# A change to a kernel

A Trainium2 kernel in Tile. Each change is traced through the code before it is run; then its result is given, and at the end why.

## The inputs

From the reference program:

~~~python
D_MODEL = 1024
BATCH = 1
SEQ = 128
DEPTH = 2
DEC_BATCH = 1
DEC_SEQ = 1024
PAST_LEN = 128
GRID_W = 64
EPS = 1e-6
ROPE_BASE = 10000.0
BLOCK = 128
NEG_INF = -1e30
D_RNN = 1024
RNN_BLOCKS = 8
RNN_BW = D_RNN // RNN_BLOCKS
CONV_W = 4
CONV_LEFT = (CONV_W - 1) // 2
LRU_C = 8.0
MLA_HEADS = 8
MLA_NOPE = 64
MLA_ROPE = 32
MLA_V = 64
Q_LORA = 384
KV_LORA = 256
MLA_WIDTH = MLA_HEADS * MLA_V
SWA_HEADS = 8
SWA_KV_HEADS = 2
SWA_GROUPS = SWA_HEADS // SWA_KV_HEADS
SWA_HD = 64
WINDOW = 128
SWA_WIDTH = SWA_HEADS * SWA_HD
N_BRANCH = 3
D_IN = (2 * D_RNN + Q_LORA + KV_LORA + MLA_ROPE + MLA_WIDTH
        + SWA_HEADS * SWA_HD + 2 * SWA_KV_HEADS * SWA_HD + SWA_WIDTH + N_BRANCH * D_MODEL)
kernel_name = "hybrid_flow_backbone_step"
~~~

The reference program's inputs, by name, type and shape:

~~~text
x_prompt: float32 [1, 128, 1024]
x_sample: float32 [1, 1024, 1024]
cache_mla_ckv: float32 [1, 2, 128, 256]
cache_mla_krope: float32 [1, 2, 128, 32]
cache_swa_k: float32 [1, 2, 128, 2, 64]
cache_swa_v: float32 [1, 2, 128, 2, 64]
state_rglru: float32 [1, 2, 2, 1024]
c: float32 [1, 1024]
c_ctx: float32 [1024]
w_mod: float32 [2, 1024, 3072]
b_mod: float32 [2, 3072]
g_norm: float32 [2, 1024]
w_in: float32 [2, 1024, 7584]
conv_w: float32 [2, 4, 1024]
conv_b: float32 [2, 1024]
lru_wa: float32 [2, 2, 8, 128, 128]
lru_ba: float32 [2, 2, 1024]
lru_wi: float32 [2, 2, 8, 128, 128]
lru_bi: float32 [2, 2, 1024]
lru_lam: float32 [2, 2, 1024]
mla_q_norm: float32 [2, 384]
mla_w_uq: float32 [2, 384, 768]
mla_kv_norm: float32 [2, 256]
mla_w_ukv: float32 [2, 256, 1024]
swa_sink: float32 [2, 8]
w_br_rnn: float32 [2, 1024, 1024]
w_br_mla: float32 [2, 512, 1024]
w_br_swa: float32 [2, 512, 1024]
w_out: float32 [2, 1024, 1024]
final_norm: float32 [1024]
~~~

## The kernel

This version passes the check below. Parts that the changes do not touch are left out, as marked.

~~~python
from contextlib import ExitStack
import numpy as np
import concourse.bass as bass
import concourse.tile as tile
from concourse import mybir
from concourse.masks import make_identity
F32 = mybir.dt.float32
F32R = mybir.dt.float32r
ACT = mybir.ActivationFunctionType
ALU = mybir.AluOpType
AX = mybir.AxisListType
PSUM = bass.MemoryType.PSUM
DRAM = bass.MemoryType.DRAM
P = 128
D = 1024
KT = 8
T = 1152
NL = 1024
NT = 9
CH = 384
NCH = 3
# ... lines 22 to 28 left out
RF = (0,) * 5 + (2,) + (1,) * 11 + (6,)
# ... lines 30 to 35 left out
def _backbone(ctx, tc, nc, a, depth):
    def pool(name, bufs=1, side="left", space=None, stack=ctx):
        kw = {} if space is None else {"space": space}
        if space is None:
            kw["side"] = side
        return stack.enter_context(tc.tile_pool(name=name, bufs=bufs, reuse_waits="tile", **kw))
    base = pool("base")
    wp = pool("wp", bufs=2)
    dr = pool("dr", space=DRAM)
    psd = pool("psd", bufs=2, space=PSUM)
    def f(x):
        return x.bitcast(F32)
    def split(hi, lo, src, hi_eng="act", lo_eng="dve"):
        if hi_eng == "act":
            nc.scalar.copy(out=hi, in_=src)
        elif hi_eng == "dve":
            nc.vector.tensor_copy(out=hi, in_=src)
        else:
            nc.gpsimd.tensor_copy(out=hi, in_=src)
        eng = nc.vector if lo_eng == "dve" else nc.gpsimd
        eng.tensor_tensor(out=lo, in0=src, in1=f(hi), op=ALU.subtract)
    def wload(src, nk, n, nm, lo_eng="pool", fp=None):
        raw = wp.tile([P, 8, P], F32, tag="wr", name=f"wr_{nm}")
        wq, t = (wp, "w") if fp is None else (fp, "f")
        hi = wq.tile([P, 8, P], F32R, tag=t + "h", name=f"wh_{nm}")
        lo = wq.tile([P, 8, P], F32R, tag=t + "l", name=f"wl_{nm}")
        def view(t):
            return t.rearrange("p k n -> p (k n)")[:, 0:nk * n].rearrange("p (k n) -> p k n", k=nk)
        raw, hi, lo = view(raw), view(hi), view(lo)
        nc.sync.dma_start(out=raw, in_=src)
        split(hi, lo, raw, "act", lo_eng)
        return hi, lo
    def mm3(ps, terms):
        n = 0
        last = 3 * len(terms) - 1
        for (ah, al), (bh, bl) in terms:
            for x, y in ((ah, bh), (ah, bl), (al, bh)):
                nc.tensor.matmul(ps, x, y, start=n == 0, stop=n == last)
                n += 1
    ident = base.tile([P, P], F32, name="ident")
    make_identity(nc, ident)
    ident_r = base.tile([P, P], F32R, name="ident_r")
    nc.vector.tensor_copy(out=ident_r, in_=ident)
    ones = base.tile([P, P], F32, name="ones")
    nc.vector.memset(ones, 1.0)
    eps_t = base.tile([P, 1], F32, name="eps_t")
    nc.vector.memset(eps_t, EPS)
    tiny_t = base.tile([P, 1], F32, name="tiny_t")
    nc.vector.memset(tiny_t, float(2.0 ** -100))
    mhalf = base.tile([P, 1], F32, name="mhalf")
    nc.vector.memset(mhalf, -0.5)
    e_t = base.tile([P, 16], F32, name="e_t")
# ... lines 88 to 90 left out
    mask = base.tile([P, 2, P], F32R, name="mask")
    nc.vector.tensor_copy(out=mask, in_=mask_f)
    fn = base.tile([P, 8], F32, name="fn")
    nc.sync.dma_start(out=fn, in_=a["fnorm"])
    rg = base.tile([P, depth, 2, 8], F32, name="rg")
    cond = base.tile([P, 8, 2], F32, name="cond")
    nc.sync.dma_start(out=cond, in_=a["cond"])
# ... lines 98 to 118 stand in the diff
                    st["ps"] = psd.tile([P, 512], F32, tag="d", name=f"mod{l}_{c}")
# ... lines 120 to 125 stand in the diff
                    return
                mr = base.tile([4, 512], F32, tag="mr", name=f"mr{l}_{c}", bufs=1)
                nc.scalar.copy(out=mr, in_=ps[0:4, :])
                ps = psd.tile([P, 512], F32, tag="d", name=f"modT{l}_{c}")
                for i in range(4):
                    nc.tensor.transpose(ps[:, 4 * i:4 * i + 4], mr[:, i * P:(i + 1) * P], ident[0:4, 0:4])
                mo = base.tile([P, 4, 4], F32, tag="mo", name=f"mo{l}_{c}", bufs=2)
                nc.vector.tensor_copy(out=mo, in_=ps[:, 0:16].rearrange("p (a b) -> p a b", b=4))
                nc.vector.tensor_tensor(
                    out=mo[:, :, 0:2], in0=mo[:, :, 0:2],
                    in1=sv[:, V_BMOD + 4 * c:V_BMOD + 4 * c + 4].unsqueeze(2).to_broadcast([P, 4, 2]), op=ALU.add)
                nc.vector.tensor_tensor(out=mod[:, 4 * c:4 * c + 4], in0=mo[:, :, 0:2], in1=mo[:, :, 2:4], op=ALU.add)
                if c == 3:
                    nc.vector.scalar_tensor_tensor(
                        out=ga, in0=mod[:, 8:16, :], scalar=1.0,
                        in1=sv[:, V_G:V_G + 8].unsqueeze(2).to_broadcast([P, 8, 2]), op0=ALU.add, op1=ALU.mult)
            return setup, [piece]
        def decay():
            lam = sv[:, V_LAM:V_LAM + 16]
            na = base.tile([P, 16], F32, tag="sp", name=f"na{l}", bufs=6)
            nc.vector.scalar_tensor_tensor(out=na, in0=lam, scalar=-1.0, in1=lam, op0=ALU.mult, op1=ALU.min)
            ex = base.tile([P, 16], F32, tag="sp", name=f"ex{l}", bufs=6)
            nc.gpsimd.tensor_tensor(out=ex, in0=e_t, in1=na, op=ALU.pow)
            den = base.tile([P, 16], F32, tag="sp", name=f"den{l}", bufs=6)
            nc.vector.tensor_scalar(out=den, in0=ex, scalar1=2.0, scalar2=None, op0=ALU.add)
            nc.vector.reciprocal(out=den, in_=den)
            s = base.tile([P, 16], F32, tag="sp", name=f"s{l}", bufs=6)
            nc.vector.tensor_tensor(out=s, in0=ex, in1=den, op=ALU.mult)
            s2 = base.tile([P, 16], F32, tag="sp", name=f"s2{l}", bufs=6)
            nc.vector.tensor_tensor(out=s2, in0=s, in1=s, op=ALU.mult)
            acc = base.tile([P, 16], F32, tag="sp", name=f"acc{l}", bufs=6)
            nc.vector.memset(acc, 1.0 / 17.0)
            for n in (15, 13, 11, 9, 7, 5, 3, 1):
                nc.vector.tensor_tensor(out=acc, in0=acc, in1=s2, op=ALU.mult)
                nc.vector.tensor_scalar(out=acc, in0=acc, scalar1=1.0 / n, scalar2=None, op0=ALU.add)
            nc.vector.tensor_tensor(out=acc, in0=acc, in1=s, op=ALU.mult)
            ng = base.tile([P, 16], F32, tag="sp", name=f"ng{l}", bufs=6)
# ... lines 163 to 169 stand in the diff
            nxt = None
            for j, pc in enumerate(pieces):
                if j == 0 and i + 1 < len(units):
                    nxt = units[i + 1][0]()
                pc(w)
                yield
            w = nxt
    def segs(c):
        if c < 2:
            return ((0, CH, 0),)
        return ((0, NL - 2 * CH, 0), (NL - 2 * CH, CH, 1))
    def rstd_of(sp, pp, ptag, xt, nm):
        acc = sp.tile([P, CH], F32, tag="ssa", name=f"ssa{nm}")
        for k in range(KT):
            if k == 0:
                nc.scalar.activation(out=acc, in_=xt[:, 0], func=ACT.Square)
                continue
            sq = sp.tile([P, CH], F32, tag="sq", name=f"sq{nm}_{k}", bufs=2)
            nc.scalar.activation(out=sq, in_=xt[:, k], func=ACT.Square)
            nc.vector.tensor_tensor(out=acc, in0=acc, in1=sq, op=ALU.add)
        ps = pp.tile([P, 512], F32, tag=ptag, name=f"ss{nm}")
        r3 = sp.tile([P, 3], F32, tag="r3", name=f"r3{nm}", bufs=2)
        for i in range(3):
            nc.tensor.matmul(ps[:, i:i + 1], acc[:, i * P:(i + 1) * P], ones[:, 0:1], start=True, stop=True)
        nc.vector.tensor_scalar(out=r3, in0=ps[:, 0:3], scalar1=1.0 / D, scalar2=EPS, op0=ALU.mult, op1=ALU.add)
        nc.gpsimd.tensor_tensor(out=r3, in0=r3, in1=mhalf.to_broadcast([P, 3]), op=ALU.pow)
        dg = sp.tile([P, 3, P], F32, tag="dg", name=f"dg{nm}")
        for i in range(3):
            nc.vector.tensor_scalar(out=dg[:, i], in0=ident, scalar1=r3[:, i:i + 1], scalar2=None, op0=ALU.mult)
        ps = pp.tile([P, 512], F32, tag=ptag, name=f"rb{nm}")
        for i in range(3):
            nc.tensor.matmul(ps[:, i * P:(i + 1) * P], ones, dg[:, i], start=True, stop=True)
# ... lines 202 to 231 stand in the diff
        yr_d = [dr.tile([P, T], F32, name=f"yr{l}_{m}") for m in range(8)]
        gm_d = [dr.tile([P, T], F32, name=f"gm{l}_{m}") for m in range(4)]
        gs_d = dr.tile([P, 4, T], F32, name=f"gs{l}")
        sg_d = [dr.tile([P, T], F32, name=f"sg{l}_{m}") for m in range(24)]
        u_d = [dr.tile([P, T], F32, name=f"u{l}_{m}") for m in range(8)]
# ... lines 237 to 241 left out
        ym_d = [dr.tile([P, T], F32, name=f"ym{l}_{m}") for m in range(4)]
        ys_d = dr.tile([P, 4, T], F32, name=f"ys{l}")
        def hchunk(k, c):
            return H[c][0][:, k], H[c][1][:, k]
        def htok(k, t):
            c, o = t // 3, (t % 3) * P
            return H[c][0][:, k, o:o + P], H[c][1][:, k, o:o + P]
        def in_unit(tag, m, evac, fp=None):
            def setup():
                return wload(a["w_fm"][l, m], KT, P, f"in{l}_{m}", fp=fp)
            def piece(c, w):
                wh, wl = w
                ps = psr.tile([P, 512], F32, tag=tag, name=f"in{l}_{m}_{c}")
                mm3(ps[:, 0:CH], [((wh[:, k], wl[:, k]), hchunk(k, c)) for k in range(KT)])
                evac(c, ps[:, 0:CH])
            return setup, [lambda w, c=c: piece(c, w) for c in range(NCH)]
        with ExitStack() as rst:
            rp = pool(f"rnn{l}", stack=rst)
            tp = pool(f"tm{l}", stack=rst)
            fp = pool(f"fw{l}", bufs=2, stack=rst)
            ep = pool(f"ev{l}", bufs=2, stack=rst)
            psr = pool(f"psr{l}", bufs=3, space=PSUM, stack=rst)
# ... lines 264 to 272 left out
            def rnn_units(ft):
# ... lines 274 to 298 left out
                def gate(d, g, c, w):
# ... lines 300 to 309 left out
                    nc.scalar.activation(out=dst[:, c0:c1], in_=ps[:, 0:c1 - c0], func=ACT.Sigmoid,
                                         bias=sv[:, vb + 8 * d + ft:vb + 8 * d + ft + 1])
# ... lines 312 to 315 left out
                def scan():
# ... lines 317 to 331 left out
                    for d in range(2):
                        nc.vector.tensor_tensor(out=ii[d], in0=ii[d], in1=tt[d], op=ALU.mult)
                        for s0, s1, ctxp in ((0, NL, False), (CTX, CTX + P, True)):
# ... lines 335 to 337 left out
                            init = 0.0 if ctxp else sv[:, V_H0 + 8 * d + ft:V_H0 + 8 * d + ft + 1]
# ... lines 339 to 348 left out
            def tm_unit(gi, evac):
                off, n = TM[gi]
                def setup():
                    wh = tp.tile([P, KT, 384], F32R, tag="twh", name=f"twh{l}_{gi}")
                    wl = tp.tile([P, KT, 384], F32R, tag="twl", name=f"twl{l}_{gi}")
                    for q in range(4):
                        raw = wp.tile([P, 8, P], F32, tag="wr", name=f"twr{l}_{gi}_{q}")
                        raw = raw.rearrange("p a b -> p (a b)")[:, 0:2 * n].rearrange("p (k n) -> p k n", k=2)
                        nc.sync.dma_start(out=raw, in_=a["w_tm"][l, :, 2 * q:2 * q + 2, off:off + n])
                        split(wh[:, 2 * q:2 * q + 2, 0:n], wl[:, 2 * q:2 * q + 2, 0:n], raw, "act", "pool")
                    return wh, wl
                def piece(t, w):
                    wh, wl = w
                    ps = psr.tile([P, 512], F32, tag="b", name=f"tm{l}_{gi}_{t}")
                    mm3(ps[:, 0:n], [(htok(k, t), (wh[:, k, 0:n], wl[:, k, 0:n])) for k in range(KT)])
                    evac(t, ps[:, 0:n])
# ... lines 365 to 385 left out
            def rope_rows(ps, nb, t, ct, st, out, nm):
                b3 = ps.rearrange("p (b e) -> p b e", e=64)
                o3 = out.rearrange("p (b e) -> p b e", e=64)
                tmp = ep.tile([P, 256], F32, tag="rt", name=f"rt{nm}")
# ... lines 390 to 392 left out
                for j in range(4):
                    i = j ^ 1
                    sbc = rope[:, t, st, 16 * j:16 * j + 16].unsqueeze(1).to_broadcast([P, nb, 16])
                    nc.vector.tensor_tensor(out=o3[:, :, 16 * j:16 * j + 16], in0=b3[:, :, 16 * i:16 * i + 16],
                                            in1=sbc, op=ALU.mult)
                nc.gpsimd.tensor_tensor(out=out, in0=out, in1=tmp[:, 0:nb * 64], op=ALU.add)
            def ev_qs(half):
                def go(t, ps):
# ... lines 401 to 404 left out
                    else:
                        nc.scalar.activation(out=o[:, 0:256], in_=ps, func=ACT.Copy, scale=0.125)
# ... lines 407 to 424 left out
                return go
            def ev_sig(dst):
                def go(c, ps):
                    o = ep.tile([P, 384], F32, tag="eo", name="osg")
                    nc.scalar.activation(out=o, in_=ps, func=ACT.Sigmoid)
# ... lines 430 to 438 stand in the diff
                if i < 4:
                    fill.append(in_unit("b", 16 + i, ev_silu(gm_d[i]), fp))
# ... lines 441 to 454 stand in the diff
                for _ in R:
                    pass
        hst.close()
        def merge(pp, tag, sp, name, nk, wsrc, ys, br, first, whole, store):
            def unit(m):
                r = {}
                def setup():
                    return wload(wsrc[m], nk, P, f"{name}{l}_{m}")
                def load(tag, src, c):
                    if not whole:
                        t = sp.tile([P, CH], F32, tag=tag, name=f"{tag}{name}{l}_{m}_{c}")
                        nc.sync.dma_start(out=t, in_=src[:, c * CH:(c + 1) * CH])
                        return t
                    if c == 0:
                        r[tag] = sp.tile([P, T], F32, tag=tag, name=f"{tag}{name}{l}_{m}", bufs=2)
                        nc.sync.dma_start(out=r[tag], in_=src)
                    return r[tag][:, c * CH:(c + 1) * CH]
                def piece(c, w):
                    wh, wl = w
                    cs = slice(c * CH, (c + 1) * CH)
                    sg = load("msg", sg_d[8 * br + m], c)
                    uo = None if first else load("muo", u_d[m], c)
                    ps = pp.tile([P, 512], F32, tag=tag, name=f"mg{name}{l}_{m}_{c}")
                    mm3(ps[:, 0:CH], [((wh[:, k], wl[:, k]), (ys[k][0][:, cs], ys[k][1][:, cs])) for k in range(nk)])
                    nc.vector.tensor_tensor(out=sg, in0=ps[:, 0:CH], in1=sg, op=ALU.mult)
                    if not first:
                        nc.gpsimd.tensor_tensor(out=sg, in0=sg, in1=uo, op=ALU.add)
                    if store is not None:
                        store(m, c, cs, sg)
                    elif not whole:
                        nc.sync.dma_start(out=u_d[m][:, cs], in_=sg)
                    elif c == NCH - 1:
                        nc.sync.dma_start(out=u_d[m], in_=r["msg"])
                return setup, [lambda w, c=c: piece(c, w) for c in range(NCH)]
            return stream([unit(m) for m in range(8)])
        with ExitStack() as ast:
            mp = pool(f"mla{l}", side="right", stack=ast)
            mst = ExitStack()
            yp = pool(f"yrp{l}", stack=mst)
            sp = pool(f"yrs{l}", bufs=3, stack=mst)
            ps6 = pool(f"ps6{l}", bufs=4, space=PSUM, stack=mst)
            ys = []
            for k in range(8):
                raw = sp.tile([P, T], F32, tag="yraw", name=f"yraw{l}_{k}", bufs=2)
                nc.sync.dma_start(out=raw, in_=yr_d[k])
                yh = yp.tile([P, T], F32R, tag=f"yh{k}", name=f"yh{l}_{k}")
                yl = yp.tile([P, T], F32R, tag=f"yl{k}", name=f"yl{l}_{k}")
# ... lines 502 to 552 left out
            KK = []
            for d in range(3):
                KK.append((mp.tile([P, 1280], F32R, name=f"kh{l}_{d}"), mp.tile([P, 1280], F32R, name=f"kl{l}_{d}")))
            for g0 in range(0, 10, 2):
# ... lines 557 to 559 left out
                cs = slice(g0 * P, (g0 + 2) * P)
                for d in range(3):
                    rs = slice(64, 128) if d == 0 else slice(0, 64)
# ... lines 563 to 576 left out
            st = {}
            def gen_k(p):
                wh, wl = wload(a["w_uk"][l, p], 2, P, f"uk{l}_{p}")
                def piece(c0, c1):
                    ps = psd.tile([P, 512], F32, tag="d", name=f"k{l}_{p}_{c0}")
                    n = c1 - c0
                    mm3(ps[:, 0:n], [((wh[:, k], wl[:, k]), (ckh[:, k, c0:c1], ckl[:, k, c0:c1])) for k in range(2)])
                    for d in range(2):
                        rs = slice(64 * d, 64 * d + 64)
                        kh, kl = kk_of(2 * p + d)
                        nc.scalar.copy(out=kh[rs, c0:c1], in_=ps[rs, 0:n])
                        nc.vector.tensor_tensor(out=kl[rs, c0:c1], in0=ps[rs, 0:n], in1=f(kh[rs, c0:c1]), op=ALU.subtract)
                return [lambda c=c: piece(*c) for c in ((0, 512), (512, 1024), (1024, 1280))]
            def gen_q(h):
                wh, wl = wload(a["w_uq"][l, h], 3, P, f"uq{l}_{h}")
# ... lines 592 to 594 left out
                def piece(c):
                    cs = slice(c * CH, (c + 1) * CH)
                    ps = psd.tile([P, 512], F32, tag="d", name=f"q{l}_{h}_{c}")
                    mm3(ps[:, 0:CH], [((wh[:, k], wl[:, k]), (cqh[:, k, cs], cql[:, k, cs])) for k in range(3)])
                    qf = mq.tile([P, CH], F32, tag="qf", name=f"qf{l}_{h}_{c}")
                    nc.vector.tensor_tensor(out=qf, in0=ps[:, 0:CH], in1=tab[:, h % 2, cs], op=ALU.mult)
                    split(qh[:, cs], ql[:, cs], qf, "act", "pool")
                return [lambda c=c: piece(c) for c in range(NCH)]
            def gen_v(g):
                wh, wl = wload(a["w_uv"][l, g], 2, 256, f"uv{l}_{g}")
                st["V", g] = {}
                def piece(t):
                    ps = psd.tile([P, 512], F32, tag="d", name=f"v{l}_{g}_{t}")
                    cs = slice(t * P, (t + 1) * P)
                    mm3(ps[:, 0:256], [((ckh[:, k, cs], ckl[:, k, cs]), (wh[:, k], wl[:, k])) for k in range(2)])
                    v = mq.tile([P, 4, P], F32R, tag="v", name=f"v{l}_{g}_{t}", bufs=11)
                    p4 = ps[:, 0:256].rearrange("p (h e) -> p h e", e=64)
                    for d in range(2):
                        ho = 64 * d
                        nc.scalar.copy(out=v[:, d::2, ho:ho + 64], in_=p4[:, d::2, :])
                    for d in range(2):
                        ho, lo = 64 * d, 64 * (1 - d)
                        nc.vector.tensor_tensor(out=v[:, d::2, lo:lo + 64], in0=p4[:, d::2, :],
                                                in1=f(v[:, d::2, ho:ho + 64]), op=ALU.subtract)
                    st["V", g][t] = v
                return [lambda t=t: piece(t) for t in range(10)]
            def soft_pieces(u):
# ... lines 622 to 624 left out
                if pr == 3:
                    pts.append(mq.tile([P, P], F32, tag="pc", name=f"pc{l}_{h}"))
# ... lines 627 to 634 left out
                def finish(i, Ss, first):
                    mx = mxs[i]
                    m = mx[:, 0:1]
                    if len(Ss) == 2:
                        m = mx[:, 2:3]
                        nc.vector.tensor_tensor(out=m, in0=mx[:, 0:1], in1=mx[:, 1:2], op=ALU.min)
                    for e in (range(len(Ss)) if first == 0 else (1, 0)):
                        S, k0 = Ss[e]
                        nc.scalar.activation(out=pts[i][:, k0:k0 + S.shape[-1]], in_=S, func=ACT.Exp, bias=m,
                                             accum_out=mx[:, 3 + e:4 + e])
                    if len(Ss) == 2:
                        nc.vector.tensor_tensor(out=mx[:, 3:4], in0=mx[:, 3:4], in1=mx[:, 4:5], op=ALU.add)
                    nc.vector.reciprocal(out=mx[:, 5:6], in_=mx[:, 3:4])
                    nc.gpsimd.tensor_scalar(out=pts[i], in0=pts[i], scalar1=mx[:, 5:6], scalar2=1.0, op0=ALU.mult, op1=ALU.mult)
# ... lines 649 to 672 left out
            def attend_pieces(u):
# ... lines 674 to 677 left out
                nm = f"{l}_{h}_{pr}"
                cs = slice(pr * 256, pr * 256 + n)
                d = h % 2
                rs, ro = slice(64 * d, 64 * d + 64), slice(64 - 64 * d, 128 - 64 * d)
# ... lines 682 to 698 left out
                def pv(j):
# ... lines 700 to 702 left out
                    for i, k in enumerate((2 * j, 2 * j + 1)):
                        if k < 9:
                            for e, x in enumerate(parts[j]):
# ... lines 706 to 709 left out
                    if pr == 3:
                        for e, x in enumerate(parts[j]):
                            nc.tensor.matmul(O[:, 256:384], V[9][:, h % 4, :], x[:, 256:384], start=e == 0, stop=e == 1)
                    tmp = mq.tile([P, CH], F32, tag="ot", name=f"ot{nm}", bufs=1)
                    gt = mq.tile([P, CH], F32, tag="gt", name=f"gt{nm}")
                    nc.sync.dma_start(out=gt[rs, 0:n], in_=gm_d[h // 2][rs, cs])
                    nc.scalar.copy(out=tmp[rs, 0:n], in_=O[ro, 0:n])
                    yt = mq.tile([P, CH], F32, tag="y", name=f"y{nm}", bufs=1)
                    nc.vector.tensor_tensor(out=yt[rs, 0:n], in0=O[rs, 0:n], in1=tmp[rs, 0:n], op=ALU.add)
                    nc.gpsimd.tensor_tensor(out=yt[rs, 0:n], in0=yt[rs, 0:n], in1=gt[rs, 0:n], op=ALU.mult)
                    nc.sync.dma_start(out=ym_d[h // 2][rs, cs], in_=yt[rs, 0:n])
                return [lambda j=j: tr(j) for j in range(5)], [lambda j=j: pv(j) for j in range(5)]
            units = [(h, pr) for h in range(8) for pr in range(4)]
            with tc.manual_schedule(engines={mybir.EngineType.PE}):
# ... lines 724 to 728 left out
                for i, u in enumerate(units):
# ... lines 730 to 742 left out
                    if W or i + 1 == len(units):
                        order += tail + W[6:]
                        tail = []
                    for pc in order:
                        pc()
# ... lines 748 to 753 stand in the diff
            KH = [swp.tile([P, 1280], F32R, name=f"skh{l}_{g}") for g in range(2)]
            KL = [swp.tile([P, 1280], F32R, name=f"skl{l}_{g}") for g in range(2)]
            VV = swp.tile([P, 10, 2, P], F32R, name=f"sv{l}")
            snk = swp.tile([P, 8], F32, name=f"snk{l}")
            qt, soft = {}, {}
            def kv_src(t):
                if t == 8:
                    return a["c_k"][l], a["c_v"][l]
# ... lines 762 to 779 stand in the diff
                for g in range(2):
                    nc.scalar.copy(out=VV[:, :, g, 64 * g:64 * g + 64], in_=vr[:, :, 64 * g:64 * g + 64])
                for g in range(2):
                    nc.vector.tensor_tensor(out=VV[:, :, g, 64 - 64 * g:128 - 64 * g], in0=vr[:, :, 64 * g:64 * g + 64],
                                            in1=f(VV[:, :, g, 64 * g:64 * g + 64]), op=ALU.subtract)
            def k_prep(t0):
                kk = qt.pop(("k", t0))
                ps = psd.tile([P, 512], F32, tag="d", name=f"skt{l}_{t0}")
                for g in range(2):
                    for i in range(2):
                        o = (2 * g + i) * P
                        nc.tensor.transpose(ps[:, o:o + P], kk[:, i, g].rearrange("p a e -> p (a e)"), ident)
                cs = slice(t0 * P, (t0 + 2) * P)
                for g in range(2):
                    nc.scalar.copy(out=KH[g][:, cs], in_=ps[:, 256 * g:256 * g + 256])
                for g in range(2):
                    nc.vector.tensor_tensor(out=KL[g][0:64, cs], in0=ps[0:64, 256 * g:256 * g + 256], in1=f(KH[g][0:64, cs]),
# ... lines 797 to 803 stand in the diff
                nc.scalar.copy(out=q, in_=ps)
                nc.vector.tensor_tensor(out=q[64:128], in0=ps[64:128], in1=f(q[64:128]), op=ALU.subtract)
                qt[t, g] = q
            def blocks_of(n):
                return [b for b in (n - 1, n, n + 1) if 0 <= b < 8] + [8] if n < 8 else [9]
            def s_soft(n, g):
                blocks = blocks_of(n)
                w = len(blocks) * P
                mx = sq.tile([P, 4, 4], F32, tag="mx", name=f"smx{l}_{n}_{g}", bufs=4)
# ... lines 813 to 815 left out
                for i, b in enumerate(blocks):
                    if runs and runs[-1][1] + runs[-1][2] == b:
                        runs[-1][2] += 1
                    else:
                        runs.append([i, b, 1])
                def head(j):
                    h = 4 * g + j
                    S = psw.tile([P, 512], F32, tag="s", name=f"ss{l}_{n}_{h}", bufs=3)
                    q = qt[n, g][:, j * P:(j + 1) * P]
                    for i, b, cnt in runs:
                        o = S[:, i * P:(i + cnt) * P]
                        ks = slice(b * P, (b + cnt) * P)
# ... lines 828 to 831 left out
                        for z, (ii, bb) in enumerate(msk):
# ... lines 833 to 837 left out
                    pt = sq.tile([P, 512], F32, tag="pt", name=f"spt{l}_{n}_{h}", bufs=12)
                    nc.scalar.activation(out=pt[:, 0:w], in_=S[:, 0:w], func=ACT.Exp, bias=mx[:, 0, j:j + 1],
                                         accum_out=mx[:, 1, j:j + 1])
                    pts.append(pt)
                    if j == 3:
                        nc.vector.tensor_tensor(out=mx[:, 2], in0=snk[:, 4 * g:4 * g + 4], in1=mx[:, 0], op=ALU.add)
                        nc.scalar.activation(out=mx[:, 2], in_=mx[:, 2], func=ACT.Exp)
                        nc.vector.tensor_tensor(out=mx[:, 1], in0=mx[:, 1], in1=mx[:, 2], op=ALU.add)
# ... lines 846 to 850 left out
            def s_attend(n, g):
# ... lines 852 to 869 left out
                def pv(i):
# ... lines 871 to 878 left out
                    rs, ro = slice(64 * g, 64 * g + 64), slice(64 - 64 * g, 128 - 64 * g)
# ... lines 880 to 892 left out
            for k in range(4):
                raw = sp.tile([P, T], F32, tag="yraw", name=f"ymraw{l}_{k}", bufs=1)
                nc.sync.dma_start(out=raw, in_=ym_d[k])
                yh = ymp.tile([P, T], F32R, name=f"ymh{l}_{k}")
                yl = ymp.tile([P, T], F32R, name=f"yml{l}_{k}")
                split(yh, yl, raw, "act", "pool" if k % 2 else "dve")
                ym.append((yh, yl))
            M = merge(psw, "m", sp, "mla", 4, a["w_br_mla"][l], ym, 1, False, True, None)
# ... lines 901 to 904 left out
            with tc.manual_schedule(engines={mybir.EngineType.PE}):
# ... lines 906 to 925 left out
                for i, (n, g) in enumerate(su):
# ... lines 927 to 930 left out
                        q_load(su[i + 4][0])
                    m1 = [lambda: mg(1)]
                    m2 = [lambda i=i: mg(2 if i >= 12 else 1 if i % 4 == 0 else 0)]
                    order = (Tp[0:1] + S[0:1] + Tp[1:2] + S[1:2] + Vp[0:1] + Tp[2:3] + m1 + Vp[1:2] + S[2:3] +
                             Tp[3:4] + Vp[2:3] + Qp + S[3:4] + m2 + Vp[3:])
# ... lines 936 to 992 stand in the diff
        H = H2
        L = Ln
    nc.sync.dma_start(out=a["o_rg"], in_=rg)
def _tables():
    def tables(rot):
# ... lines 998 to 1008 left out
    cs, ss = tables(64)
    s = np.float32(96.0 ** -0.5)
    nope = np.full((64, T), s, np.float32)
    co = np.full((32, T), s, np.float32)
    si = np.zeros((32, T), np.float32)
    co[:, :NL] = cm.T * s
    si[:, :NL] = sm.T * s
    ev = np.concatenate([nope, co, si])
    od = np.concatenate([co, si, nope])
    qtab = np.ascontiguousarray(np.stack([ev, od], axis=1))
    rope_k = np.stack([cm.reshape(8, P, 32), sm.reshape(8, P, 32)], axis=2).transpose(1, 0, 2, 3)
    rope_s = np.stack([cs.reshape(8, P, 64), ss.reshape(8, P, 64)], axis=2).transpose(1, 0, 2, 3)
# ... lines 1021 to 1023 left out
    mask = np.stack([lowm, upm], axis=1)
    c = np.ascontiguousarray
    return {"qtab": c(qtab), "rope_k": c(rope_k), "rope_s": c(rope_s), "mask": c(mask)}
def _layout(i):
# ... lines 1028 to 1030 left out
    out = {"x": c(x.T.reshape(KT, P, T).transpose(1, 0, 2))}
# ... lines 1032 to 1035 left out
    wm = i["w_mod"].reshape(dep, 4, 2, P, 6, 512)
    out["w_mod"] = c(wm.transpose(0, 4, 1, 3, 2, 5))
    def mt(w):
        lead, kk, n = w.shape[:-2], w.shape[-2] // P, w.shape[-1] // P
# ... lines 1040 to 1064 left out
    sv = np.zeros((dep, P, V_N), np.float32)
# ... lines 1066 to 1104 left out
~~~

## The check

Each version is built for the chip and then run in the instruction-level simulator with its race detector on. The run must end, and the outputs must be finite and agree with the reference within bounds. A version can fail by a data race, a semaphore race, a deadlock, NaN or inf, wrong values, a read of memory that it has not written, or a refusal by the build. The simulator fills memory that was never written with NaN and refuses most reads of bytes that still belong to an earlier tile. Tile gives a tile its slot at its first write; tiles of one tag take their slots in the order in which the code first writes them, while other ready work may be reordered; a deadlock over slots is found when the kernel is built.

## Change 1, to the kernel above

~~~diff
--- before.py
+++ after.py
@@ -98,21 +98,28 @@
     sc = base.tile([P, 8, 2], F32, name="sc")
     nc.scalar.activation(out=sc, in_=cond, func=ACT.Sigmoid)
     nc.vector.tensor_tensor(out=sc, in0=sc, in1=cond, op=ALU.mult)
+    scf = base.tile([P, 8, 4], F32, name="scf")
+    nc.vector.memset(scf, 0.0)
+    nc.vector.tensor_copy(out=scf[:, :, 0:2], in_=sc)
     sc4 = base.tile([P, 8, 4], F32R, name="sc4")
     nc.vector.tensor_copy(out=sc4[:, :, 0:2], in_=sc)
     nc.vector.tensor_tensor(out=sc4[:, :, 2:4], in0=sc, in1=f(sc4[:, :, 0:2]), op=ALU.subtract)
-    def prepare(l, fp=None):
+    def prepare(l, fp):
         sv = base.tile([P, V_N], F32, tag="sv", name=f"sv{l}", bufs=2)
         nc.sync.dma_start(out=sv, in_=a["sv"][l])
         mod = base.tile([P, 24, 2], F32, tag="mod", name=f"mod{l}", bufs=2)
         ga = base.tile([P, 8, 2], F32, tag="ga", name=f"ga{l}", bufs=2)
         s4 = base.tile([P, 16], F32, tag="s4", name=f"s4{l}", bufs=2)
         m8 = base.tile([P, 16], F32, tag="m8", name=f"m8{l}", bufs=2)
-        st = {}
+        st = {"fp": fp}
         def unit(c, q):
+            direct = l == 0 and c < 4
             def setup():
-                st["w"] = wload(a["w_mod"][l, c, q], 2, 512, f"wm{l}_{c}_{q}", "dve" if fp is None and q % 2 else "pool", fp)
-                return st["w"]
+                if direct:
+                    w = fp.tile([P, 2, 512], F32, tag="wm", name=f"wm{c}_{q}", bufs=6)
+                    nc.sync.dma_start(out=w, in_=a["w_mod"][l, c, q])
+                    return w, None
+                return wload(a["w_mod"][l, c, q], 2, 512, f"wm{l}_{c}_{q}", fp=st["fp"])
             def piece(w):
                 wh, wl = w
                 if q == 0:
@@ -120,6 +127,9 @@
                 ps = st["ps"]
                 for k in range(2):
                     kk = 2 * q + k
+                    if direct:
+                        nc.tensor.matmul(ps[0:4, :], scf[:, kk, :], wh[:, k, :], start=kk == 0, stop=kk == 7)
+                        continue
                     nc.tensor.matmul(ps[0:4, :], sc4[:, kk, :], wh[:, k, :], start=kk == 0, stop=False)
                     nc.tensor.matmul(ps[0:4, :], sc4[:, kk, :], wl[:, k, :], start=False, stop=kk == 7)
                 if q < 3:
@@ -163,7 +173,7 @@
             nc.vector.tensor_scalar(out=ng, in0=lam, scalar1=-4.0, scalar2=0.0, op0=ALU.mult, op1=ALU.max)
             nc.vector.scalar_tensor_tensor(out=s4, in0=acc, scalar=8.0, in1=ng, op0=ALU.mult, op1=ALU.add)
             nc.vector.tensor_scalar(out=m8, in0=s4, scalar1=-2.0, scalar2=None, op0=ALU.mult)
-        return {"sv": sv, "mod": mod, "ga": ga, "s4": s4, "m8": m8}, [unit(c, q) for c in range(6) for q in range(4)], decay
+        return {"sv": sv, "mod": mod, "ga": ga, "s4": s4, "m8": m8, "st": st}, [unit(c, q) for c in range(6) for q in range(4)], decay
     def stream(units):
         w = units[0][0]()
         for i, (_, pieces) in enumerate(units):
@@ -202,30 +212,47 @@
         rs = sp.tile([P, CH], F32, tag="rs", name=f"rs{nm}")
         nc.scalar.copy(out=rs, in_=ps[:, 0:CH])
         return rs
-    def make_h(sp, pp, ptag, hp, xt, c, L, nm):
-        rs = rstd_of(sp, pp, ptag, xt, nm)
+    def make_h(sp, hp, xt, rs, c, L, nm):
         hh = hp.tile([P, KT, CH], F32R, tag=f"h{c}", name=f"hh{nm}")
         hl = hp.tile([P, KT, CH], F32R, tag=f"l{c}", name=f"hl{nm}")
         for k in range(KT):
-            ht = sp.tile([P, CH], F32, tag="ht", name=f"ht{nm}_{k}", bufs=2)
-            nc.vector.tensor_tensor(out=ht, in0=xt[:, k], in1=rs, op=ALU.mult)
+            if rs is None:
+                ht = xt[:, k]
+            else:
+                ht = sp.tile([P, CH], F32, tag="ht", name=f"ht{nm}_{k}", bufs=3)
+                nc.vector.tensor_tensor(out=ht, in0=xt[:, k], in1=rs, op=ALU.mult)
             for s0, s1, w in segs(c):
-                nc.scalar.activation(out=ht[:, s0:s1], in_=ht[:, s0:s1], func=ACT.Identity,
-                                     scale=L["ga"][:, k, w:w + 1], bias=L["mod"][:, k, w:w + 1])
-            split(hh[:, k], hl[:, k], ht, "act", "dve")
+                sc, sh = L["ga"][:, k, w:w + 1], L["mod"][:, k, w:w + 1]
+                nc.scalar.activation(out=hh[:, k, s0:s1], in_=ht[:, s0:s1], func=ACT.Identity, scale=sc, bias=sh)
+                nc.gpsimd.tensor_scalar(out=ht[:, s0:s1], in0=ht[:, s0:s1], scalar1=sc, scalar2=sh,
+                                        op0=ALU.mult, op1=ALU.add)
+            nc.vector.tensor_tensor(out=hl[:, k], in0=ht, in1=f(hh[:, k]), op=ALU.subtract)
         return hh, hl
-    L, mod_units, decay = prepare(0)
-    for setup, pieces in mod_units:
-        pieces[0](setup())
-    decay()
     hst = ExitStack()
     hp = pool("hp0", side="right", stack=hst)
     H = []
-    with tc.tile_pool(name="init", bufs=2, reuse_waits="tile") as sp:
+    with ExitStack() as ist:
+        sp = pool("init", bufs=2, stack=ist)
+        psi = pool("psi", bufs=2, space=PSUM, stack=ist)
+        xts = [sp.tile([P, KT, CH], F32, tag="xt", name=f"xt{c}", bufs=3) for c in range(NCH)]
+        def load_x(c):
+            nc.sync.dma_start(out=xts[c], in_=a["x"][:, :, c * CH:(c + 1) * CH])
+        def norm_x(c):
+            rs = rstd_of(sp, psi, "i", xts[c], f"i{c}")
+            for k in range(KT):
+                nc.vector.tensor_tensor(out=xts[c][:, k], in0=xts[c][:, k], in1=rs, op=ALU.mult)
+        load_x(0)
+        L, mod_units, decay = prepare(0, sp)
+        for i, (setup, pieces) in enumerate(mod_units[:16]):
+            pieces[0](setup())
+            if i in (4, 10):
+                load_x(i // 5)
         for c in range(NCH):
-            xt = sp.tile([P, KT, CH], F32, tag="xt", name=f"xt{c}")
-            nc.sync.dma_start(out=xt, in_=a["x"][:, :, c * CH:(c + 1) * CH])
-            H.append(make_h(sp, psd, "d", hp, xt, c, L, f"i{c}"))
+            norm_x(c)
+        for c in range(NCH):
+            H.append(make_h(sp, hp, xts[c], None, c, L, f"i{c}"))
+        decay()
+        mod_units = mod_units[16:]
     for l in range(depth):
         sv = L["sv"]
         xsrc = a["x"] if l == 0 else xdr
@@ -430,9 +457,11 @@
                     nc.sync.dma_start(out=dst[:, c * CH:(c + 1) * CH], in_=o)
                 return go
             tms = (ev_cq, ev_ck, ev_qs(0), ev_qs(1), ev_kv)
-            Ln, mod_units, decay = prepare(l + 1, fp) if l + 1 < depth else (None, [], None)
+            L["st"]["fp"] = fp
+            Ln, more, decay = prepare(l + 1, fp) if l + 1 < depth else (None, [], None)
             if decay:
                 decay()
+            mod_units = mod_units + more
             fill = []
             for i in range(5):
                 fill.append(tm_unit(i, tms[i]))
@@ -441,14 +470,14 @@
                     fill.append(in_unit("b", 20 + i, ev_silu(gs_d[:, i]), fp))
             for m in range(24):
                 fill.append(in_unit("b", 24 + m, ev_sig(sg_d[m]), fp))
-                fill += mod_units[m:m + 1]
+                fill += mod_units[m:m + 1] + mod_units[24 + m:25 + m]
             F = stream(fill)
             R = stream([u for ft in range(8) for u in rnn_units(ft)])
             with tc.manual_schedule(engines={mybir.EngineType.PE}):
                 for ft in range(8):
                     for i in range(18):
                         next(R)
-                        for _ in range(RF[i]):
+                        for _ in range(5 if l and ft == 0 and i == 1 else RF[i]):
                             next(F, None)
                 for _ in F:
                     pass
@@ -748,6 +777,7 @@
         with ExitStack() as sst:
             ymp = pool(f"ymp{l}", side="right", stack=sst)
             sp = pool(f"mgs{l}", bufs=2, side="right", stack=sst)
+            sqa = pool(f"swaa{l}", bufs=2, stack=sst)
             swp = pool(f"swa{l}", stack=sst)
             sq = pool(f"swaq{l}", bufs=2, stack=sst)
             psw = pool(f"psw{l}", bufs=2, space=PSUM, stack=sst)
@@ -762,18 +792,18 @@
                 s = kv_d[min(t, 8)]
                 return s[:, 0:P], s[:, P:2 * P]
             def q_load(t):
-                qr = sq.tile([P, 8, 2, 64], F32, tag="qr", name=f"qr{l}_{t}")
+                qr = sqa.tile([P, 8, 2, 64], F32, tag="qr", name=f"qr{l}_{t}")
                 for i in range(2):
                     nc.sync.dma_start(out=qr[:, :, i, :], in_=qs_d[t].rearrange("p (h e) -> p h e", e=64))
                 qt["raw", t] = qr
             def k_load(t0):
-                kk = sq.tile([P, 2, 2, 2, 64], F32, tag="kk", name=f"kk{l}_{t0}")
+                kk = sqa.tile([P, 2, 2, 2, 64], F32, tag="kk", name=f"kk{l}_{t0}")
                 for t in (t0, t0 + 1):
                     for i in range(2):
                         nc.sync.dma_start(out=kk[:, t - t0, :, i, :], in_=kv_src(t)[0].rearrange("p (g e) -> p g e", g=2))
                 qt["k", t0] = kk
             def v_load():
-                vr = sq.tile([P, 10, P], F32, tag="vr", name=f"vr{l}", bufs=1)
+                vr = sqa.tile([P, 10, P], F32, tag="vr", name=f"vr{l}", bufs=1)
                 nc.sync.dma_start(out=vr[:, 0:8], in_=kv_d[0:8].rearrange("t p e -> p t e")[:, :, P:2 * P])
                 for t in (8, 9):
                     nc.sync.dma_start(out=vr[:, t], in_=kv_src(t)[1])
@@ -797,7 +827,7 @@
                                             op=ALU.subtract)
             def q_prep(t, g):
                 qr = qt["raw", t]
-                q = sq.tile([P, 512], F32R, tag="qt", name=f"qt{l}_{t}_{g}", bufs=5)
+                q = sqa.tile([P, 512], F32R, tag="qt", name=f"qt{l}_{t}_{g}", bufs=5)
                 ps = psd.tile([P, 512], F32, tag="d", name=f"sqt{l}_{t}_{g}")
                 for i in range(4):
                     nc.tensor.transpose(ps[:, i * P:(i + 1) * P], qr[:, 4 * g + i].rearrange("p a e -> p (a e)"), ident)
@@ -936,57 +966,82 @@
                     for pc in order:
                         pc()
                 mg(24)
+        mod_units = []
         fst = ExitStack()
         hst = ExitStack()
         hp = pool(f"hp{l + 1}", side="right", stack=hst)
         UH = [hp.tile([P, KT, CH], F32R, tag=f"h{c}", name=f"uh{l}_{c}") for c in range(NCH)]
         UL = [hp.tile([P, KT, CH], F32R, tag=f"l{c}", name=f"ul{l}_{c}") for c in range(NCH)]
         ps6 = pool(f"psf{l}", bufs=6, space=PSUM, stack=fst)
-        with ExitStack() as wst:
-            ysp = pool(f"ysp{l}", stack=wst)
-            sp = pool(f"sws{l}", bufs=3, stack=wst)
-            ysw = []
-            for k in range(4):
-                raw = sp.tile([P, T], F32, tag="yraw", name=f"ysraw{l}_{k}", bufs=2)
-                nc.sync.dma_start(out=raw, in_=ys_d[:, k, :])
-                yh = ysp.tile([P, T], F32R, name=f"ysh{l}_{k}")
-                yl = ysp.tile([P, T], F32R, name=f"ysl{l}_{k}")
-                split(yh, yl, raw, "act", "pool")
-                ysw.append((yh, yl))
-            def keep_u(m, c, cs, sg):
-                split(UH[c][:, m], UL[c][:, m], sg, "act", "dve")
-            for _ in merge(ps6, "f", sp, "swa", 4, a["w_br_swa"][l], ysw, 2, False, True, keep_u):
-                pass
+        ysp = pool(f"ysp{l}", bufs=2, stack=fst)
+        sp = pool(f"sws{l}", bufs=3, stack=fst)
+        fp = pool(f"fp{l}", stack=fst)
         last = l + 1 == depth
         if not last:
             xdr = dr.tile([P, KT, T], F32, name=f"x{l + 1}")
-        fp = pool(f"fp{l}", stack=fst)
         H2 = [None] * NCH
-        for chunks in ((0, 1), (2,)):
-            xn = {c: fp.tile([P, KT, CH], F32, tag="xn", name=f"xn{l}_{c}", bufs=2) for c in chunks}
-            for m in range(KT):
-                wh, wl = wload(a["w_out"][l, m], KT, P, f"wo{l}_{m}_{chunks[0]}")
-                for c in chunks:
-                    cs = slice(c * CH, (c + 1) * CH)
-                    xo = fp.tile([P, CH], F32, tag="xo", name=f"xo{l}_{m}_{c}", bufs=3)
-                    nc.sync.dma_start(out=xo, in_=xsrc[:, m, cs])
-                    ps = ps6.tile([P, 512], F32, tag="f", name=f"wo{l}_{m}_{c}")
-                    mm3(ps[:, 0:CH], [((wh[:, k], wl[:, k]), (UH[c][:, k], UL[c][:, k])) for k in range(KT)])
-                    for s0, s1, w in segs(c):
-                        nc.vector.scalar_tensor_tensor(out=xn[c][:, m, s0:s1], in0=ps[:, s0:s1],
-                                                       scalar=L["mod"][:, 16 + m, w:w + 1], in1=xo[:, s0:s1],
-                                                       op0=ALU.mult, op1=ALU.add)
-                    if not last:
-                        nc.sync.dma_start(out=xdr[:, m, cs], in_=xn[c][:, m])
-            for c in chunks:
+        xn = [None] * NCH
+        ysw = [None] * NCH
+        def load_y(c):
+            raw = ysp.tile([P, 4, CH], F32, tag="yr", name=f"ysraw{l}_{c}", bufs=1)
+            nc.sync.dma_start(out=raw, in_=ys_d[:, :, c * CH:(c + 1) * CH])
+            yh = ysp.tile([P, 4, CH], F32R, tag="yh", name=f"ysh{l}_{c}")
+            yl = ysp.tile([P, 4, CH], F32R, tag="yl", name=f"ysl{l}_{c}")
+            split(yh, yl, raw, "act", "dve")
+            ysw[c] = yh, yl
+        def swa_unit(m, c):
+            cs = slice(c * CH, (c + 1) * CH)
+            def setup():
+                return wload(a["w_br_swa"][l, m], 4, P, f"swa{l}_{m}_{c}")
+            def piece(w):
+                sg = sp.tile([P, CH], F32, tag="msg", name=f"msgs{l}_{m}_{c}")
+                nc.sync.dma_start(out=sg, in_=sg_d[16 + m][:, cs])
+                uo = sp.tile([P, CH], F32, tag="muo", name=f"muos{l}_{m}_{c}")
+                nc.sync.dma_start(out=uo, in_=u_d[m][:, cs])
+                ps = ps6.tile([P, 512], F32, tag="f", name=f"mgs{l}_{m}_{c}")
+                yh, yl = ysw[c]
+                mm3(ps[:, 0:CH], [((w[0][:, k], w[1][:, k]), (yh[:, k], yl[:, k])) for k in range(4)])
+                nc.vector.tensor_tensor(out=sg, in0=ps[:, 0:CH], in1=sg, op=ALU.mult)
+                nc.gpsimd.tensor_tensor(out=sg, in0=sg, in1=uo, op=ALU.add)
+                split(UH[c][:, m], UL[c][:, m], sg, "act", "dve")
+            return setup, [piece]
+        def out_unit(m, chunks):
+            def setup():
+                return wload(a["w_out"][l, m], KT, P, f"wo{l}_{m}_{chunks[0]}")
+            def piece(c, w):
+                cs = slice(c * CH, (c + 1) * CH)
+                if m == 0:
+                    xn[c] = fp.tile([P, KT, CH], F32, tag="xn", name=f"xn{l}_{c}", bufs=2)
+                xo = fp.tile([P, CH], F32, tag="xo", name=f"xo{l}_{m}_{c}", bufs=3)
+                nc.sync.dma_start(out=xo, in_=xsrc[:, m, cs])
+                ps = ps6.tile([P, 512], F32, tag="f", name=f"wo{l}_{m}_{c}")
+                mm3(ps[:, 0:CH], [((w[0][:, k], w[1][:, k]), (UH[c][:, k], UL[c][:, k])) for k in range(KT)])
+                for s0, s1, w_ in segs(c):
+                    nc.vector.scalar_tensor_tensor(out=xn[c][:, m, s0:s1], in0=ps[:, s0:s1],
+                                                   scalar=L["mod"][:, 16 + m, w_:w_ + 1], in1=xo[:, s0:s1],
+                                                   op0=ALU.mult, op1=ALU.add)
                 if not last:
-                    H2[c] = make_h(fp, ps6, "f", hp, xn[c], c, Ln, f"h{l}_{c}")
-                else:
-                    rs = rstd_of(fp, ps6, "f", xn[c], f"y{c}")
-                    for k in range(KT):
-                        nc.vector.scalar_tensor_tensor(out=xn[c][:, k], in0=xn[c][:, k], scalar=fn[:, k:k + 1], in1=rs,
-                                                       op0=ALU.mult, op1=ALU.mult)
-                        nc.sync.dma_start(out=a["o_y"][:, k, c * CH:(c + 1) * CH], in_=xn[c][:, k])
+                    nc.sync.dma_start(out=xdr[:, m, cs], in_=xn[c][:, m])
+            return setup, [lambda w, c=c: piece(c, w) for c in chunks]
+        def finish(c):
+            rs = rstd_of(fp, ps6, "f", xn[c], f"y{l}_{c}")
+            if not last:
+                H2[c] = make_h(fp, hp, xn[c], rs, c, Ln, f"h{l}_{c}")
+                return
+            for k in range(KT):
+                nc.vector.scalar_tensor_tensor(out=xn[c][:, k], in0=xn[c][:, k], scalar=fn[:, k:k + 1], in1=rs,
+                                               op0=ALU.mult, op1=ALU.mult)
+                nc.sync.dma_start(out=a["o_y"][:, k, c * CH:(c + 1) * CH], in_=xn[c][:, k])
+        load_y(0)
+        load_y(1)
+        for _ in stream([swa_unit(m, c) for c in range(2) for m in range(8)] + [out_unit(m, (0, 1)) for m in range(8)]):
+            pass
+        load_y(2)
+        finish(0)
+        finish(1)
+        for _ in stream([swa_unit(m, 2) for m in range(8)] + [out_unit(m, (2,)) for m in range(8)]):
+            pass
+        finish(2)
         fst.close()
         if last:
             hst.close()
~~~

### Trace

1. Hunks in order.
 - Hunk 1: adds `scf` (F32, zero-padded). `prepare` takes `fp` as required. `st` carries `fp`. For layer 0, c < 4, units load tag `wm` (6 slots) from the init pool.
 - Hunk 2: one F32 matmul per kk on that path.
 - Hunk 3: `prepare` returns `st`.
 - Hunk 4: `make_h` takes `rs`, writes `hh` directly on ScalarE, and rewrites `ht` on GpSimd. The init block gains `psi` (2 banks) and three `xt` tiles, with loads spread through the modulation loop. 16 of 24 units run there.
 - Hunks 5 to 7: the remaining layer-0 units join the fill. RF becomes 5 at one place.
 - Hunks 8 to 11: SWA `qr`, `kk`, `vr`, `qt` move to pool `sqa`.
 - Hunk 12: the tail is restructured into `swa_unit`, `out_unit` and `finish`, with chunked `ysw`.

2. `scf`: `memset(scf, 0.0)`, then columns 0:2 are copied from `sc`. The matmul `ps[0:4, :]` contracts 128 partitions with M=4, N=512, exactly one bank. The group starts at kk=0 and stops at kk=7. Rows 2:4 come out zero, so `mo[:, :, 0:2] + mo[:, :, 2:4]` still gives the modulation. Both operands are F32 and `wh` is written by the DMA in `setup`. Nothing is wrong there.

3. `wm` slots: 16 direct units each take one of 6 slots. Setup and piece run back to back, so slot reuse waits only for earlier matmuls. `st["ps"]` is made at q=0 and drained at q=3. With c=0..3, `mod[:, 0:16]` is written, and at c==3 `ga` is formed from `mod[:, 8:16]`. `make_h` needs `mod[:, 0:8]` and `ga`, so both have a writer before use.

4. The `xt` loads. Who writes each of the three tiles? `xts` makes three tiles with `bufs=3`; each is unwritten until `load_x(c)` runs `nc.sync.dma_start(out=xts[c], in_=a["x"][:, :, c * CH:(c + 1) * CH])`. The calls are `load_x(0)` before the loop, then `if i in (4, 10): load_x(i // 5)`. By hand:
 - i=0..3: no call.
 - i=4: 4 // 5 = 0, so `load_x(0)` a second time.
 - i=5..9: no call.
 - i=10: 10 // 5 = 2, so `load_x(2)`.
 - i=11..15: no call.
 The indices loaded are 0, 0, 2. Chunk 1 is never loaded.

5. Is there any other writer of `xts[1]` before its first read? The only other writes are in `norm_x`, `tensor_tensor(out=xts[c][:, k], in0=xts[c][:, k], ...)`, and in `make_h`, in place on `ht = xt[:, k]`. Both come after `rstd_of(sp, psi, "i", xts[c], ...)`, whose first instruction is `nc.scalar.activation(out=acc, in_=xt[:, 0], func=ACT.Square)`. For c=1 this reads a tile that nothing has written. Tile gives a slot at the first write, so at this read the tile does not even have one. `for c in range(NCH): norm_x(c)` runs c=1 unconditionally. If bytes were read anyway they would be the NaN fill, but the read itself comes first.

6. The repeated load of `xts[0]` is harmless: it rewrites the same 12,288 bytes per partition with the same data before `norm_x(0)`, as a tracked write after write.

7. `make_h` operands: ScalarE writes F32R `hh` with [P,1] scale and bias. GpSimd then rewrites `ht` in SBUF, with two F32 [P,1] scalars. The ScalarE read precedes that overwrite in the traced dependencies. VectorE subtracts afterwards. No PSUM operand reaches GpSimd. The Trainium skill states ScalarE's affine has a single rounding; a last-bit difference from GpSimd only enters the small part `hl`.

8. Fill indices: at l=0, `mod_units` has 8 + 24 = 32 entries. m=0 takes 0 and 24, m=7 takes 7 and 31, m=8..23 take 8..23, so all 32 appear once. Entry 24 is layer 1's c=4, q=0, so two groups are open at once in `psd`'s two slots. At m=3, layer 0's group ends and its ps is copied to `mr`; `modT` can take that released slot. Layer 1's q=3 follows. No cycle shows there, given that the other fill units after that point use `psr`. Whether the rnn pieces use `psd` or the `wr` slots in a way that matters for the extra 5 is in left-out lines.

9. `wload(..., fp=st["fp"])` is evaluated in `setup`, after `L["st"]["fp"] = fp`, so the closed init pool is not used for layer 0's late units.

10. SWA pool move: `sqa` has bufs 2, explicit counts (`vr` 1, `qt` 5) are kept, and the tags are unchanged. Slot counts equal those of `sq`.

11. Tail: `load_y(0)` and `load_y(1)` fill both `yh`/`yl` slots. `load_y(2)` is issued after all of the first stream, so reuse waits on matmuls already issued. `UH[c]` is written for m=0..7 before `out_unit` of the same chunks. `xn[2]` takes a slot after `finish(0)` is issued, and `finish(2)` follows its units. `u_d` is read per chunk from DRAM after the whole-row store by the second merge, a tracked dependency. PSUM here is 2 + 6 = 8 banks, full but within the limit.

12. Weighing: steps 4 and 5 give a fault certain on every schedule, in the initial block. The open question in step 8 is only possible. The expected failure is a read of a never-written tile, `xts[1]`, in `rstd_of`; NaN would be merely its consequence if the read were let through.

Verdict before the run: it reads memory that it has not written, or goes out of bounds (chance of passing: 2 in 100).

### Result

The version read memory that it had not written, or went out of bounds.

~~~text
RuntimeError: Attempt to read data for sbuf tensor xt1_111 (id: 22) accessed memory that's uninitialized
~~~

## Trying a fix

Steps 4 and 5 found this fault. In the message, `xt1_111` is `xts[1]`, allocated in the initial block, and 111 and id 22 only identify it. Division by 5 maps indices 4 and 10 to chunks 0 and 2; the repair must supply chunk 1 before `norm_x(1)`.

~~~diff
--- before.py
+++ after.py
@@ -247,5 +247,5 @@
             pieces[0](setup())
             if i in (4, 10):
-                load_x(i // 5)
+                load_x(i // 4)
         for c in range(NCH):
             norm_x(c)
~~~

Now 4 // 4 = 1 and 10 // 4 = 2, so with the call before the loop all three chunks are loaded once, in slot order, before `norm_x`. The patch adds no tile or space and removes a duplicate load. The remaining risk is a later fault hidden by this early stop: the interleaved layer modulation groups in `psd`, or left-out lines. Chance of passing: 88 in 100.

The patched version passed the check.

The run bears out the index slip; the patched version was not run on a chip. `load_x(i // 4)` cures the fault: `xts[1]` now gets its own data before `norm_x(1)`. No order is added beyond the missing load, and only the duplicate load is given up, so the spread of loads through the modulation loop stays. The pass covers the whole version; no run tested the other hunks alone.

## Why change 1 failed

The deciding rule, that a version can fail by a read of memory that it has not written, comes from the check. The missing load comes from the code. Before the change, each `xt` was loaded inside its own `c` loop, with `c` as the index, so no chunk could be skipped.

A chip would be harmed too (not run). No line copies columns 384 to 767 of `a["x"]` into `xts`, so `H[1]` would be computed from whatever those SBUF bytes held.

The trace in hindsight. The forecast was right, by the true cause, in steps 4 and 5. False is step 1's hunk numbering: "Hunks 5 to 7", "Hunks 8 to 11" and "Hunk 12". The diff prints ten hunks: the fill is 5 and 6, the SWA pool move 7 to 9, the tail 10. The 12,288 bytes and the 32 fill units recount correctly. Step 5's remark that the tile has no slot at the read is not shown by the message. Step 8 left one doubt on left-out lines. The patched version keeps those lines and passed the simulator, which closes that doubt for the check only. No second fault showed.

To carry over. When per-chunk loads are moved out of their loop and triggered from another loop's counter, evaluate the index expression at each trigger value and check that every chunk is loaded before its first read.
